# A change to a kernel

A Trainium2 kernel in Tile for eight cores. Each change is traced through the code before it is run; then its result is given, and at the end why.

## The inputs

From the reference program:

~~~python
D_MODEL = 1024
BATCH = 1
SEQ = 512
DEPTH = 2
CTX_LEN = 256
GRID_W = 64
RWKV_HEAD_DIM = 64
RWKV_DIM = D_MODEL
RWKV_HEADS = RWKV_DIM // RWKV_HEAD_DIM
DECAY_LORA = 64
ICLR_LORA = 64
GATE_LORA = 128
CONV_DIM = D_MODEL // 2
CONV_WIDTH = 31
SGU_DIM = D_MODEL // 2
SGU_GROUPS = 8
CHUNK = 128
D_FF = ((8 * D_MODEL // 3 + 255) // 256) * 256
N_BRANCH = 3
NORM_EPS = 1e-6
LN_EPS = 1e-5
GN_EPS = 64e-5
OFF_R = 0
OFF_K = OFF_R + RWKV_DIM
OFF_V = OFF_K + RWKV_DIM
OFF_WF = OFF_V + RWKV_DIM
OFF_WB = OFF_WF + DECAY_LORA
OFF_AF = OFF_WB + DECAY_LORA
OFF_AB = OFF_AF + ICLR_LORA
OFF_G = OFF_AB + ICLR_LORA
RWKV_COLS = OFF_G + GATE_LORA
OFF_CONV = RWKV_COLS
OFF_SGU = OFF_CONV + 2 * CONV_DIM
OFF_GATE = OFF_SGU + 2 * SGU_DIM
P_IN = OFF_GATE + N_BRANCH * D_MODEL
kernel_name = "hybrid_rwkv7_conformer_sgu_prefix_dit"
~~~

The reference program's inputs, by name, type and shape, before any split over the cores:

~~~text
x: bfloat16 [1, 512, 1024]
c: bfloat16 [1, 1024]
ctx: bfloat16 [1, 256, 1024]
c_ctx: bfloat16 [1024]
w_mod: bfloat16 [2, 1024, 6144]
b_mod: bfloat16 [2, 6144]
norm1_g: bfloat16 [2, 1024]
norm2_g: bfloat16 [2, 1024]
w_in: bfloat16 [2, 1024, 8576]
rwkv_shift: bfloat16 [2, 3, 3456]
rwkv_w0: bfloat16 [2, 2, 1024]
rwkv_w_up: bfloat16 [2, 2, 64, 1024]
rwkv_a0: bfloat16 [2, 2, 1024]
rwkv_a_up: bfloat16 [2, 2, 64, 1024]
rwkv_g_up: bfloat16 [2, 128, 1024]
rwkv_k_k: bfloat16 [2, 1024]
rwkv_k_a: bfloat16 [2, 1024]
rwkv_r_k: bfloat16 [2, 1024]
rwkv_gn_g: bfloat16 [2, 1024]
rwkv_gn_b: bfloat16 [2, 1024]
rwkv_out: bfloat16 [2, 1024, 1024]
conv_dw: bfloat16 [2, 31, 512]
conv_dw_b: bfloat16 [2, 512]
conv_ln_g: bfloat16 [2, 512]
conv_ln_b: bfloat16 [2, 512]
conv_out: bfloat16 [2, 512, 1024]
sgu_ln_g: bfloat16 [2, 512]
sgu_ln_b: bfloat16 [2, 512]
sgu_w: bfloat16 [2, 8, 128, 128]
sgu_b: bfloat16 [2, 8, 128]
sgu_out: bfloat16 [2, 512, 1024]
w_merge: bfloat16 [2, 1024, 1024]
ffn_w_in: bfloat16 [2, 1024, 5632]
ffn_w_out: bfloat16 [2, 2816, 1024]
final_norm_g: bfloat16 [1024]
~~~

## The kernel

This version passes the check below. Parts that the changes do not touch are left out, as marked.

~~~python
import ml_dtypes
import numpy as np
import concourse.bass as bass
from concourse import mybir
from concourse.masks import make_identity
AF = mybir.ActivationFunctionType
OP = mybir.AluOpType
F32 = mybir.dt.float32
BF = mybir.dt.bfloat16
I32 = mybir.dt.int32
ds = bass.ds
ALL = ("core_a", "core_b", "hbm")
GROUPS = [list(range(8))]
E05 = 0.6065306597126334
def input_shard_spec():
    return {
        "x": (None, ALL, None),
        "ctx": (None, ALL, None),
        "rwkv_w0": (None, None, ALL),
        "rwkv_w_up": (None, None, None, ALL),
        "rwkv_a0": (None, None, ALL),
        "rwkv_a_up": (None, None, None, ALL),
# ... lines 23 to 35 left out
def _dbg(name, ap):
    pass
def kernel(tc, ins, outs):
# ... lines 39 to 41 left out
    V, A, G, PE, SP = nc.vector, nc.scalar, nc.gpsimd, nc.tensor, nc.sync
    from contextlib import ExitStack
    es = ExitStack()
    with es:
# ... lines 46 to 51 left out
        def ps(tag, shape, dt=F32):
            return pp.tile(shape, dt, name="ps_" + tag, tag=tag)
        nosync = mybir.DependencyInfo(mybir.DependencyClass.NoSync, mybir.DependencyReason.DATA)
        def mmg(mms):
            first = None
            for o, lh, rh in mms:
                i = PE.matmul(o, lhsT=lh, rhs=rh, start=first is None, stop=True, skip_group_check=True)
                if first is None:
                    first = i
                else:
                    tc.add_manual_dep(i.ins, first.ins.name, nosync, reason="bank clear first")
            return i
        epst = cp.tile([128, 1], F32, name="epst")
        V.memset(epst[:], 64e-5)
        HC = 64.0 / 9
        def inv_sqrt(o, x):
            oi, xi = o.bitcast(I32), x.bitcast(I32)
            w = rp.tile([128, 96], F32, name="nw")[0:o.shape[0], 0:o.shape[1]]
            V.tensor_scalar(oi, xi, 1, None, OP.arith_shift_right)
            yield V.tensor_scalar(oi, oi, -1.0, 1597463007.0, OP.mult, OP.add)
            yield V.tensor_tensor(w, o, o, OP.mult)
            yield V.tensor_tensor(w, w, x, OP.mult)
            yield V.scalar_tensor_tensor(w, w, -10.0 / 3, w, OP.add, OP.mult)
            yield V.scalar_tensor_tensor(o, w, 5.0, o, OP.add, OP.mult)
        def newton(o, x):
            for _ in inv_sqrt(o, x):
                pass
        def rsq(o, i, e):
            x = rp.tile([128, 96], F32, name="nx")[0:o.shape[0], 0:o.shape[1]]
            V.tensor_scalar(x, i, e, HC, OP.add, OP.mult)
            newton(o, x)
        sync = mybir.DependencyInfo(mybir.DependencyClass.Sync, mybir.DependencyReason.DATA)
        def after(dmas, ins):
            for q in dmas:
                tc.add_manual_dep(q.ins, ins.ins.name, sync, reason="keep bulk loads off the exchanges")
        warm = cp.tile([128, 1], F32, name="warm")
        def preload(f, ins):
            with tc.issue_after(ins.ins):
                act(warm[:], epst[:], f)
        def keep_warm(n, ins, cols=512):
            t = ps("mm", [128, 512])
            first = None
            for _ in range(n):
                x_ = PE.matmul(t[:, 0:cols], lhsT=ones[:], rhs=smask[:].rearrange("p c t -> p (c t)")[:, 0:cols], start=True, stop=True)
                if first is None:
                    first = x_
                    after([x_], ins)
                else:
                    tc.add_manual_dep(x_.ins, first.ins.name, nosync, reason="in one run")
        def pad2(t):
            return t.rearrange("p h (a f) -> p (h a) f", a=2)[:, 0:4:3, :]
        def act(o, i, f, **k):
            return A.activation(o, i, f, **k)
        def collective(out_ap, in_ap, **pat):
            with tc.collective(replica_groups=GROUPS, shared_outs=[out_ap], sems=1) as cc:
                (recv,) = cc.sems
                inc = cc.remote_dma_broadcast_einops(out_ap, in_ap, remote_sem=recv, **pat)
                cc.wait_inc(recv, 16, acquire=[out_ap])
        def gather_h(o, i):
            cut = [(o[:, :, h * 4:h * 4 + 4, :].rearrange("p r k t -> p r (k t)"), i[:, h * 4:h * 4 + 4, :].rearrange("p k t -> p (k t)")) for h in range(2)]
            with tc.collective(replica_groups=GROUPS, shared_outs=[x[0] for x in cut], sems=2) as cc:
                for (d_, s_), sem in zip(cut, cc.sems):
                    cc.remote_dma_broadcast_einops(d_, s_, remote_sem=sem, repeat="R p f -> S p R f")
                for (d_, s_), sem in zip(cut, cc.sems):
                    cc.wait_inc(sem, 16, acquire=[d_])
        xin = ap.tile([96, 1024], BF, name="xin", tag="R1")
        SP.dma_start(out=xin[0:32, :], in_=ins["ctx"][0, :, :])
        SP.dma_start(out=xin[32:96, :], in_=ins["x"][0, :, :])
        crow = cp.tile([16, 128], BF, name="crow")
        SP.dma_start(out=crow[0:8, :], in_=ins["c"][0, :].rearrange("(k p) -> k p", p=128))
        SP.dma_start(out=crow[8:16, :], in_=ins["c_ctx"][:].rearrange("(k p) -> k p", p=128))
        wm = [wp.tile([128, 8, 6, 128], BF, name=f"wm{l}", tag=f"X{l}") for l in range(2)]
        def load_mod(l, j):
            return SP.dma_start(out=wm[l][:, :, j, :], in_=ins["w_mod"][l].rearrange("(k p) c -> p k c", p=128)[:, :, ds(j * 1024 + pid * 128, 128)])
        load_mod(0, 1)
        load_mod(0, 0)
        def load_layer(l, behind=None):
            W, q = {}, []
            src = ins["w_in"][l].rearrange("(k p) c -> p k c", p=128)
            t = wp.tile([128, 8, 816], BF, name=f"win{l}", tag="win")
            for i in range(3):
                q.append(SP.dma_start(out=t[:, :, 384 + i * 16:400 + i * 16], in_=src[:, :, ds(3072 + i * 128 + pid * 16, 16)]))
            for i in (1, 2, 0):
                q.append(SP.dma_start(out=t[:, :, i * 128:(i + 1) * 128], in_=src[:, :, ds(i * 1024 + pid * 128, 128)]))
            W["win"] = t
            if behind is not None:
                after(q[:3], behind[0])
# ... lines 139 to 141 left out
        def load_late(l, W):
            src, t, q = ins["w_in"][l].rearrange("(k p) c -> p k c", p=128), W["win"], []
            t2 = wp.tile([128, 8, 256], BF, name=f"wcs{l}", tag="wcs")
            for i, o in enumerate((3456, 4480, 3968, 4992)):
                q.append(SP.dma_start(out=t2[:, :, i * 64:(i + 1) * 64], in_=src[:, :, ds(o + pid * 64, 64)]))
            W["wcs"] = t2
            if l == 0:
                after(q, h0i)
            else:
                load_gates(l, W)
        def load_gates(l, W):
            src, t = ins["w_in"][l].rearrange("(k p) c -> p k c", p=128), W["win"]
            return [SP.dma_start(out=t[:, :, 432 + i * 128:432 + (i + 1) * 128], in_=src[:, :, ds(5504 + i * 1024 + pid * 128, 128)]) for i in range(3)]
        def load_out(l, W):
            q = []
            t = wp.tile([128, 8, 1024], BF, name=f"wcso{l}", tag="X1")
            q.append(SP.dma_start(out=t[:, 0:4, :], in_=ins["conv_out"][l].rearrange("(r p) d -> p r d", p=128)))
            q.append(SP.dma_start(out=t[:, 4:8, :], in_=ins["sgu_out"][l].rearrange("(r p) d -> p r d", p=128)))
            W["cso"] = t
            t = wp.tile([128, 8, 1024], BF, name=f"wro{l}", tag="X0")
            q.append(SP.dma_start(out=t[:], in_=ins["rwkv_out"][l].rearrange("(r p) d -> p r d", p=128)))
            W["ro"] = t
            return q
        def load_merge(l, W):
            t = wp.tile([128, 8, 1024], BF, name=f"wmg{l}", tag="X2")
            SP.dma_start(out=t[:], in_=ins["w_merge"][l].rearrange("(r p) d -> p r d", p=128))
            W["mg"] = t
        def load_ffn_in(l, W):
            t = wp.tile([128, 8, 704], BF, name=f"wfi{l}", tag="win")
            src = ins["ffn_w_in"][l].rearrange("(k p) c -> p k c", p=128)
            W["fi"] = t
            return [SP.dma_start(out=t[:, :, 0:352], in_=src[:, :, ds(pid * 352, 352)]),
                    SP.dma_start(out=t[:, :, 352:704], in_=src[:, :, ds(2816 + pid * 352, 352)])]
        def load_ffn_out(l, W, i):
            src = ins["ffn_w_out"][l].rearrange("(r q) d -> q r d", q=352)
            W.setdefault("fo", {})
            n = min(128, 352 - i * 128)
            t = wp.tile([128, 8, 1024], BF, name=f"wfo{l}_{i}", tag=("X1", "X0", "X2")[i])
            W["fo"][i] = t
            return SP.dma_start(out=t[0:n, :, :], in_=src[i * 128:i * 128 + n, :, :])
        brow = cp.tile([12, 128], BF, name="brow")
        for l in range(2):
            A.dma_start(out=brow[l * 6:l * 6 + 6, :], in_=ins["b_mod"][l].rearrange("(j c) -> j c", j=6)[:, ds(pid * 128, 128)])
        idb = cp.tile([128, 128], BF, name="idb")
        make_identity(nc, idb[:])
        ones = cp.tile([128, 128], BF, name="ones")
        V.memset(ones[:], 1.0 / 1024)
        smask = cp.tile([128, 6, 129], BF, name="smask")
        V.memset(smask[:], 1.0)
        V.memset(smask[:, :, 0:1], 0.0)
        xT = ap.tile([128, 8, 96], F32, name="xT")
        for hf in range(2):
            t = ps("mm", [128, 4, 96], BF)
            for k in range(4):
                PE.transpose(t[:, k, :], xin[:, (hf * 4 + k) * 128:(hf * 4 + k + 1) * 128], idb[0:96, 0:96])
            V.tensor_copy(xT[:, hf * 4:hf * 4 + 4, :], t[:])
        amod = cp.tile([128, 2, 2, 2, 8], F32, name="amod")
        hg = cp.tile([128, 2, 2, 8], F32, name="hg")
        def derive_amod(l, wh):
            for s in range(2):
                V.scalar_tensor_tensor(
                    amod[:, l, wh, s, :], modv(l, 1 + 3 * wh, s), 1.0,
                    pT[:, base["n1" if wh == 0 else "n2"] + l * 8:base["n1" if wh == 0 else "n2"] + l * 8 + 8],
                    OP.add, OP.mult)
        SL = ((0, 32, 1), (32, 96, 0))
        def rms_mod(dst, l, wh, final=False, plain=False, t0=0):
            n = 96 - t0
            sq = r1.tile([128, 8, 96], BF, name="sq", tag="ba")
            xa = r1.tile([128, 8, 96], F32, name="xa", tag="fa")
            t = ps("mm", [128, 96])
            for hf in range(2):
                ks = slice(hf * 4, hf * 4 + 4)
# ... lines 214 to 222 left out
            rstd = rp.tile([128, 96], F32, name="rstd", tag="rs")
# ... lines 224 to 238 left out
        csil = cp.tile([16, 128], BF, name="csil")
        preload(AF.Sigmoid, act(csil[:], crow[:], AF.Silu))
        t = ps("mm", [128, 16], BF)
        PE.transpose(t[:], csil[:], idb[0:16, 0:16])
        sc = cp.tile([128, 2, 8], BF, name="sc")
        V.tensor_copy(sc[:], t[:].rearrange("p (s k) -> p s k", s=2))
        def modulation(items, name):
            own = cp.tile([128, len(items), 2], F32, name="own" + name)
            full = cp.tile([128, 8, len(items), 2], F32, name="mod" + name)
            pm = ps("mm", [128, len(items), 2])
            for i, (l, j) in enumerate(items):
                for k in range(8):
                    PE.matmul(pm[:, i, :], lhsT=wm[l][:, k, j, :], rhs=sc[:, :, k], start=(k == 0), stop=(k == 7))
                yield None
            l, j = items[0]
            yield V.tensor_tensor(own[:], pm[:], bT[:, l * 6 + j:l * 6 + j + len(items)].unsqueeze(2).to_broadcast([128, len(items), 2]), OP.add)
            collective(full[:].rearrange("p r a b -> p r (a b)"), own[:].rearrange("p a b -> p (a b)"), repeat="R p f -> S p R f")
            for i, (l, j) in enumerate(items):
                mods[(l, j)] = (full, i)
        mods = {}
        bT = cp.tile([128, 12], F32, name="bT")
        t = ps("mm", [128, 12], BF)
        PE.transpose(t[:], brow[:], idb[0:12, 0:12])
        V.tensor_copy(bT[:], t[:])
        def modv(l, j, s, k=slice(0, 8)):
            full, i = mods[(l, j)]
            return full[:, k, i, s]
        one1 = cp.tile([1, 128], BF, name="one1")
        V.memset(one1[:], 1.0)
        oi = list(modulation([(0, 0), (0, 1)], "a"))[-1]
        hown0 = ap.tile([128, 8, 96], BF, name="hown", tag="hown")
        h0i = rms_mod(hown0, 0, 0, plain=True)
        H0 = ap.tile([128, 8, 8, 96], BF, name="H", tag="H")
        gather_h(H0, hown0)
        prow = cp.tile([128, 128], BF, name="prow")
        crw = cp.tile([128, 128], BF, name="crw")
# ... lines 275 to 278 left out
        def prows(name, src, n):
            base[name] = pos[0]
            (A if name in ("n1", "sh_k", "w0", "a0") else SP).dma_start(out=prow[pos[0]:pos[0] + n, :], in_=src)
            pos[0] += n
# ... lines 283 to 303 left out
        srow = cp.tile([1, 2, 64 + 64 + 128], BF, name="srow")
# ... lines 305 to 307 left out
        sguw = cp.tile([128, 2, 128], BF, name="sguw")
        SP.dma_start(out=sguw[:], in_=ins["sgu_w"].rearrange("l g p q -> p (l g) q"))
        wup = cp.tile([128, 2, 128], BF, name="wup")
        SP.dma_start(out=wup[:], in_=ins["rwkv_w_up"].rearrange("l d k c -> (d k) l c"))
        aup = cp.tile([128, 2, 128], BF, name="aup")
        SP.dma_start(out=aup[:], in_=ins["rwkv_a_up"].rearrange("l d k c -> (d k) l c"))
        gup = cp.tile([128, 2, 128], BF, name="gup")
        SP.dma_start(out=gup[:], in_=ins["rwkv_g_up"].rearrange("l k c -> k l c"))
        ones512 = cp.tile([128, 128], BF, name="ones512")
        V.memset(ones512[:], 1.0 / 512)
        bo = cp.tile([128, 128], BF, name="bo")
        bo64 = cp.tile([128, 128], BF, name="bo64")
# ... lines 320 to 324 left out
        cen = cp.tile([128, 128], BF, name="cen")
# ... lines 326 to 341 left out
        gmask = cp.tile([128, 2, 512], BF, name="gmask")
        lmask = cp.tile([128, 7, 256], BF, name="lmask")
        pT = cp.tile([128, 128], F32, name="pT")
        t = ps("mm", [128, 128], BF)
        PE.transpose(t[:], prow[:], idb[:])
        V.tensor_copy(pT[:], t[:])
        V.tensor_scalar(pT[:, base["clg"]:base["clg"] + 16], pT[:, base["clg"]:base["clg"] + 16], 0.5, None, OP.mult)
        def pc(name, i):
            return pT[:, base[name] + i:base[name] + i + 1]
        omka = cp.tile([128, 2], F32, name="omka")
        V.tensor_scalar(omka[:], pT[:, base["k_a"]:base["k_a"] + 2], -1.0, 1.0, OP.mult, OP.add)
        ork = cp.tile([128, 2, 128], BF, name="ork")
        for l in range(2):
            V.tensor_scalar(ork[:, l, :], bo[:], pc("r_k", l), None, OP.mult)
        cT = cp.tile([128, 96], F32, name="cT")
        idd = cp.tile([128, 64], BF, name="idd")
        dwd = cp.tile([128, 24, 64], BF, name="dwd")
        dwi = lambda l, j: j // 2 if l == 0 else 16 + (j - 8) // 2
        swT = cp.tile([128, 2, 128], BF, name="swT")
        lng = cp.tile([128, 2], F32, name="lng")
        sgb = cp.tile([128, 2, 128], F32, name="sgb")
        lbb = cp.tile([128, 2, 128], BF, name="lbb")
        def late_params():
            after([SP.dma_start(out=gmask[:], in_=nc.inline_tensor(gm.astype(ml_dtypes.bfloat16), name="gmaskc")[:]),
                   SP.dma_start(out=lmask[:], in_=nc.inline_tensor(lm.reshape(128, 7, 256).astype(ml_dtypes.bfloat16), name="lmaskc")[:])], hm)
            t = ps("mm", [128, 96], BF)
            PE.transpose(t[:], crw[0:96, :], idb[0:96, 0:96])
            V.tensor_copy(cT[:], t[:])
            V.tensor_tensor(idd[:], idb[:, 0:64], idb[:, 64:128], OP.add)
            for ll in range(2):
                for j in (range(0, 31, 2) if ll == 0 else range(8, 23, 2)):
                    G.tensor_scalar(dwd[:, dwi(ll, j), :], idd[:], cT[:, ll * 31 + j:ll * 31 + j + 1], 0.5, OP.mult, OP.mult)
        def sgu_params():
            V.memset(lbb[:], 0.0)
            for ll in range(2):
                t = ps("mm", [128, 128], BF)
                PE.transpose(t[:], sguw[:, ll, :], idb[:])
                A.copy(swT[:, ll, :], t[:])
                t = ps("mm", [128, 128])
                PE.matmul(t[:, 0:64], lhsT=one1[:], rhs=srow[:, ll, 0:64], start=True, stop=True)
                V.tensor_copy(lbb[:, ll, 64:128], t[:, 0:64])
                t = ps("mm", [128, 128])
                PE.matmul(t[:, 0:1], lhsT=srow[:, ll, 0:128], rhs=one1[:, 0:1], start=True, stop=True)
                V.tensor_copy(lng[:, ll:ll + 1], t[:, 0:1])
                t = ps("mm", [128, 128])
                PE.matmul(t[:], lhsT=lbb[:, ll, :], rhs=swT[:, ll, :], start=True, stop=False)
                PE.matmul(t[:], lhsT=one1[:], rhs=srow[:, ll, 128:256], start=False, stop=True)
                V.tensor_copy(sgb[:, ll, :], t[:])
        Wst = ap.tile([128, 2, 6, 128], BF, name="Wst")
        G.memset(Wst[:], 0.0)
        Vz = ap.tile([128, 6, 2, 128], BF, name="Vz")
        G.memset(Vz[:], 0.0)
        vbz = ap.tile([128, 6, 128], BF, name="vbz")
        G.memset(vbz[:], 0.0)
        Az = ap.tile([128, 3, 4, 128], BF, name="Az")
        G.memset(Az[:], 0.0)
        MVz = ap.tile([128, 3, 4, 128], BF, name="MVz")
        G.memset(MVz[:], 0.0)
        S1 = upadL = upadC = upadV = sbv = cs_u = None
        for l in range(2):
            last = l == 1
            W = W0 if l == 0 else load_layer(l)
            if l == 0:
                H = H0
# ... lines 406 to 414 left out
            else:
                hown = ap.tile([128, 8, 96], BF, name="hown", tag="hown")
                li = rms_mod(hown, l, 0)
                keep_warm(10, li)
                H = ap.tile([128, 8, 8, 96], BF, name="H", tag="H")
                gather_h(H, hown)
            _dbg(f"H{l}", H)
            projs, updma = [], None
            def proj(w, c0, m, seg, tag="mm"):
                n = 512 if seg == 1 else 256
                t = ps(tag, [m, 8, n // 8])
                a, b = (32, 96) if seg == 1 else (0, 32)
                for k in range(8):
                    pji = PE.matmul(t[:], lhsT=w[:, k, c0:c0 + m], rhs=H[:, :, k, a:b], start=(k == 0), stop=(k == 7))
                projs.append(pji)
                return t[:].rearrange("p r t -> p (r t)")
            load_late(l, W)
            win, wcs = W["win"], W["wcs"]
            SEG = ((0, 0, 256, 1), (1, 256, 768, 259))
            segs = (SEG[1],) if last else SEG
            la = 256 if last else 0
            def conv_sgu():
                nonlocal updma, S1, upadL, upadC, upadV, sbv, cs_u
                S1 = ap.tile([128, 4, 8, 96], BF, name="S1", tag="S1")
                upad = ap.tile([128, 1408], BF, name="upad", tag="upad")
# ... lines 440 to 445 left out
                sbv = ap.tile([128, 768], BF, name="sbv", tag="sbv")
                cs_u = ap.tile([128, 768], BF, name="cs_u", tag="cs_u")
                for seg, a, b, o in segs:
                    n = b - a
                    ta = proj(wcs, 0, 128, seg, "g")
                    tb = proj(wcs, 128, 128, seg, "g")
                    act(sbv[0:64, a:b], tb[0:64, :], AF.Tanh, scale=0.5)
                    A.copy(sbv[64:128, a:b], tb[64:128, :])
                    V.tensor_copy(cs_u[64:128, a:b], ta[64:128, :])
                    sb = sbv[0:64, a:b]
                    if seg == 0:
                        V.scalar_tensor_tensor(upadC[0:64, 15:271], sb, 1.0, ta[0:64, :], OP.add, OP.mult)
                    elif l == 0:
                        V.scalar_tensor_tensor(upadL[0:64, :, 15:79], sb.rearrange("p (r t) -> p r t", r=8), 1.0, ta[0:64, :].rearrange("p (r t) -> p r t", r=8), OP.add, OP.mult)
                    else:
                        V.scalar_tensor_tensor(upadV[0:64, 7:15, :], sb.rearrange("p (r t) -> p r t", r=8), 1.0, ta[0:64, :].rearrange("p (r t) -> p r t", r=8), OP.add, OP.mult)
                    if seg == 0:
                        SP.dma_start(out=upad[64:128, 752:1037], in_=upad[0:64, 753:1038])
                    elif l == 0:
                        updma = SP.dma_start(out=upad[64:128, 0:751], in_=upad[0:64, 1:752])
                    else:
                        SP.dma_start(out=upad[64:128, 0:1344], in_=upad[0:64, 64:1408])
            zs = {}
            for nm in ("l", "k", "v", "r"):
                c0 = {"r": 0, "k": 128, "v": 256, "l": 384}[nm]
                m = 48 if nm == "l" else 128
                skip = last and nm == "r"
                zp = rp.tile([128, 772], BF, name="zp")
                for c in (0, 257, 258, 771):
                    V.memset(zp[0:m, c:c + 1], 0.0)
                z = ap.tile([128, 768], BF, name="z_" + nm)
                if skip:
                    G.memset(z[:, 0:256], 0.0)
                for seg, a, b, o in SEG:
                    if skip and seg == 0:
                        continue
                    t = proj(win, c0, m, seg)
                    A.copy(zp[0:m, o:o + b - a], t)
                    n = b - a
                    t1 = rp.tile([128, 512], BF, name="t1")
                    t2 = rp.tile([128, 512], BF, name="t2")
                    sc3 = [pc("sh_" + nm, l * 3 + q)[0:m] for q in range(3)]
                    A.mul(t1[0:m, 0:n], t, sc3[1])
                    V.scalar_tensor_tensor(t2[0:m, 0:n], zp[0:m, o - 1:o - 1 + n], sc3[0], t1[0:m, 0:n], OP.mult, OP.add)
                    zfirst = V.scalar_tensor_tensor(z[0:m, a:b], zp[0:m, o + 1:o + 1 + n], sc3[2], t2[0:m, 0:n], OP.mult, OP.add)
                zs[nm] = z
                if nm == "l":
                    lo3 = ap.tile([128, 3, 768], BF, name="lo3")
                    collective(lo3[:], z[0:48, :], repeat="R (j p) f -> S (R p) j f", sizes={"j": 3})
                if nm == ("r", "k")[l]:
                    if l == 0:
                        with tc.issue_after(projs[-1].ins):
                            late_params()
                            conv_sgu()
                    else:
                        conv_sgu()
                if nm == "k":
                    zk_i = zfirst
            zr, zk, zv = zs["r"], zs["k"], zs["v"]
            _dbg(f"zk{l}", zk)
            th0 = lo3[:, 0, :]
            thi = act(th0, th0, AF.Tanh)
            if l == 0:
                after(load_gates(l, W), zk_i)
                after([load_mod(0, j) for j in range(2, 6)] + [load_mod(1, j) for j in range(6)], updma)
            sgs, avs = [], []
            for d in range(2):
                sg = r1.tile([128, 6, 129], F32, name="sg", tag="f" + "ac"[d])
                av = r1.tile([128, 768], BF, name="av", tag="b" + "ab"[d])
                V.memset(sg[:, :, 0:1], 0.0)
                for seg, a, b, o in SEG:
                    n = b - a
                    t = ps("x", [128, 512])
                    PE.matmul(t[:, 0:n], lhsT=wup[d * 64:(d + 1) * 64, l, :], rhs=th0[d * 64:(d + 1) * 64, a:b], start=True, stop=True)
                    act(sg[:, a // 128:b // 128, 1:129], t[:, 0:n].rearrange("p (c t) -> p c t", t=128), AF.Sigmoid, bias=pc("w0", l * 2 + d))
                    t = ps("x", [128, 512])
                    PE.matmul(t[:, 0:n], lhsT=aup[d * 64:(d + 1) * 64, l, :], rhs=lo3[d * 64:(d + 1) * 64, 1, a:b], start=True, stop=True)
                    lsig = act(av[:, a:b], t[:, 0:n], AF.Sigmoid, bias=pc("a0", l * 2 + d))
                sgs.append(sg)
                avs.append(av)
            gsig = lo3[:, 2, :]
            kx = ap.tile([128, 768], BF, name="kx", tag="kx")
            V.tensor_scalar(kx[:], zk[:], pc("k_k", l), None, OP.mult)
            ksq = r1.tile([128, 768], BF, name="ksq", tag="bc")
            act(ksq[:], kx[:], AF.Square)
            kk = ap.tile([128, 768], BF, name="kk", tag="kk")
            n12 = ps("x", [128, 6, 2])
            for c in range(6):
                PE.matmul(n12[:, c, :], lhsT=ksq[:, c * 128:(c + 1) * 128], rhs=bo[:, 0:128:64], start=True, stop=True)
            x12 = rp.tile([128, 12], F32, name="x12")
            V.tensor_scalar(x12[:], n12[:].rearrange("p c h -> p (c h)"), 1e-24, HC, OP.max, OP.mult)
            y12 = rp.tile([128, 12], F32, name="y12")
            newton(y12[:], x12[:])
            ye = r1.tile([128, 12, 64], BF, name="ye", tag="bd")
            gye = G.tensor_copy(ye[:], y12[:].unsqueeze(2).to_broadcast([128, 12, 64]))
            t = ps("x", [128, 768], BF)
            for c in range(6):
                PE.transpose(t[:, c * 128:(c + 1) * 128], ye[:, c * 2:c * 2 + 2, :].rearrange("p h f -> p (h f)"), idb[:])
            kki = V.tensor_tensor(kk[:], kx[:], t[:], OP.mult)
            _dbg(f"kk{l}", kk)
            if l == 0:
                with tc.issue_after(projs[-1].ins):
                    sgu_params()
            for c in range(6):
                t = ps("x", [128, 128], BF)
                PE.transpose(t[:], zv[:, c * 128:(c + 1) * 128], idb[:])
                A.copy(pad2(Vz[:, c]), t[:].rearrange("p (h f) -> p h f", h=2))
            D, exps = [], []
            big = wp.tile([128, 8192], BF, name="big", tag="X2")
            c6 = lambda x: x.rearrange("p (c t) -> p c t", c=6)
            for d in range(2):
                sg, av = sgs[d], avs[d]
                cf = r1.tile([128, 6, 129], F32, name="cf", tag="f" + "bd"[d])
                V.tensor_tensor_scan(cf[:].rearrange("p c t -> p (c t)"), smask[:].rearrange("p c t -> p (c t)"), sg[:].rearrange("p c t -> p (c t)"), 0.0, OP.mult, OP.add)
                mid = rp.tile([128, 6], F32, name="mid")
                V.tensor_copy(mid[:], cf[:, :, 64])
                g0 = rp.tile([128, 6], F32, name="g0")
                V.tensor_tensor(g0[:], cf[:, :, 128], mid[:], OP.subtract)
                gl = rp.tile([128, 6], F32, name="gl")
                order = [0, 1, 2, 3, 4, 5] if d == 0 else [1, 0, 5, 4, 3, 2]
                V.memset(gl[:], 0.0)
                if d == 0:
                    V.tensor_tensor(gl[:, 0:5], g0[:, 0:5], mid[:, 1:6], OP.add)
                else:
                    V.tensor_tensor(gl[:, 1:2], g0[:, 0:1], mid[:, 1:2], OP.add)
                    V.tensor_tensor(gl[:, 0:1], g0[:, 5:6], mid[:, 0:1], OP.add)
                    V.tensor_tensor(gl[:, 3:6], g0[:, 2:5], mid[:, 3:6], OP.add)
                gam = ap.tile([128, 6], F32, name=f"gam{d}")
                with tc.issue_after(lsig.ins):
                    act(gam[:], gl[:], AF.Exp, scale=-E05)
                V.tensor_tensor(cf[:], cf[:], mid[:].unsqueeze(2).to_broadcast([128, 6, 129]), OP.subtract)
                ex, inc = cf[:, :, 0:128], cf[:, :, 1:129]
                if d == 0:
                    ea = r1.tile([128, 6, 128], BF, name="ea", tag="bc")
                    eb = r1.tile([128, 6, 128], BF, name="eb", tag="bd")
                    er = r1.tile([128, 6, 128], BF, name="er", tag="be")
                else:
                    ea = rp.tile([128, 772], BF, name="zp")[:, 0:768].rearrange("p (c t) -> p c t", c=6)
                    eb = rp.tile([128, 772], BF, name="zp")[:, 0:768].rearrange("p (c t) -> p c t", c=6)
                    er = ap.tile([128, 8, 96], BF, name="er", tag="hown")[:].rearrange("p k t -> p (k t)").rearrange("p (c t) -> p c t", c=6)
                es_ = ExitStack()
                es_.enter_context(tc.issue_after(lsig.ins))
                if d == 0:
                    exps += [act(ea[:], ex, AF.Exp, scale=-E05), act(eb[:], inc, AF.Exp, scale=E05), act(er[:], inc, AF.Exp, scale=-E05)]
                else:
                    exps += [act(ea, inc, AF.Exp, scale=E05), act(eb, ex, AF.Exp, scale=-E05), act(er, ex, AF.Exp, scale=E05)]
                es_.close()
                AR = big[:, d * 1536:(d + 1) * 1536].rearrange("p (c a t) -> p c a t", c=6, a=2)
                BK = big[:, 3072 + d * 1536:3072 + (d + 1) * 1536].rearrange("p (a t) -> p a t", a=2)
                V.tensor_tensor(AR[:, :, 0, :], c6(kk[:]), ea if d else ea[:], OP.mult)
                V.tensor_tensor(AR[:, :, 1, :], c6(zr[:]), er if d else er[:], OP.mult)
                ebf = eb.rearrange("p c t -> p (c t)") if d else eb[:].rearrange("p c t -> p (c t)")
                kd = r1.tile([128, 768], BF, name="kd", tag="bf") if d == 0 else ap.tile([128, 768], BF, name="kd1", tag="z_l")
                E = G if d else V
                E.tensor_scalar(kd[:], av[:], pc("k_a", l), omka[:, l:l + 1], OP.mult, OP.add)
                E.tensor_tensor(kd[:], kd[:], zk[:], OP.mult)
                V.tensor_tensor(BK[:, 1, :], kd[:], ebf, OP.mult)
                V.tensor_tensor(av[:], av[:], kk[:], OP.mult)
                V.tensor_tensor(BK[:, 0, :], av[:], ebf, OP.mult)
                D.append((AR, BK, gam, order))
            def conv_taps():
                for seg, a, b, o in segs:
                    n = b - a
                    pcv = ps("p", [64, 8, n // 8])
                    taps = range(0, 31, 2) if not (last and seg == 1) else range(8, 23, 2)
                    for j in taps:
                        kp = 64 if j == taps[-1] else 128
                        if seg == 0:
                            rhs = upadC[0:kp, j:j + 256].rearrange("p (r t) -> p r t", r=8)
                        elif l == 0:
                            rhs = upadL[0:kp, :, j:j + 64]
                        else:
                            rhs = upadV[0:kp, j - 8:j, :]
                        cvi = PE.matmul(pcv[:], lhsT=dwd[0:kp, dwi(l, j), :], rhs=rhs, start=(j == taps[0]), stop=(j == taps[-1]))
                        if j == taps[-1]:
                            ta_, tb_ = (32, 96) if seg == 1 else (0, 32)
                            act(S1[0:64, 3, :, ta_:tb_], pcv[:], AF.Identity, bias=cT[0:64, 62 + l:63 + l])
            if l == 0:
                conv_taps()
            for seg, a, b, o in segs:
                ta_, tb_ = (32, 96) if seg == 1 else (0, 32)
                for j in range(3):
                    tg = proj(win, 432 + j * 128, 128, seg, "p")
                    act(S1[:, j, :, ta_:tb_], tg.rearrange("p (r t) -> p r t", r=8), AF.Tanh, scale=0.5)
            with ExitStack() as aft:
                for x_ in exps:
                    aft.enter_context(tc.issue_after(x_.ins))
                act(gsig[:, la:768], gsig[:, la:768], AF.Tanh, scale=0.5)
                G.tensor_scalar(gsig[:, la:768], gsig[:, la:768], 0.5, 0.5, OP.mult, OP.add)
                act(sbv[64:128, la:768], sbv[64:128, la:768], AF.Gelu_apprx_tanh)
                act(cs_u[64:128, la:768], cs_u[64:128, la:768], AF.Gelu_apprx_tanh)
            if last:
                conv_taps()
            tiles = list(range(2, 6)) if last else list(range(6))
            n0 = tiles[0]
            nt = 6 - n0
            st_own = ap.tile([128, 2, 6], F32, name="st_own")
            if last:
                V.memset(st_own[:, :, 0:2], 0.0)
            t = ps("mm", [128, 6, 64], BF)
            for n_ in tiles:
                PE.transpose(t[:, n_, :], sbv[64:128, n_ * 128:(n_ + 1) * 128], idb[64:128, 64:128])
            vg = ap.tile([128, 6, 64], F32, name="vg", tag="mT")
            vsq = r1.tile([128, 6, 64], F32, name="vsq", tag="fa")
            act(vsq[:, n0:6, :], t[:, n0:6, :], AF.Square)
            V.tensor_reduce(st_own[:, 0, n0:6], t[:, n0:6, :], mybir.AxisListType.X, OP.add)
            A.copy(vg[:, n0:6, :], t[:, n0:6, :])
            V.tensor_reduce(st_own[:, 1, n0:6], vsq[:, n0:6, :], mybir.AxisListType.X, OP.add)
            st_all = ap.tile([128, 8, 12], F32, name="st_all")
            collective(st_all[:], st_own[:].rearrange("p a b -> p (a b)"), repeat="R p f -> S p R f")
            if last:
                after(load_out(l, W), zfirst)
            else:
                mod_b = modulation([(0, j) for j in range(2, 6)] + [(1, j) for j in range(6)], "b")
            ut = ap.tile([128, 3, 4, 4, 128], BF, name="ut", tag="H")
            bk1 = ap.tile([128, 3, 2, 2, 128], BF, name="bk1", tag="ylo")
            def half(t2, par, lev):
                m = 1 << lev
                return t2.rearrange("p q (b a m) -> p q b a m", a=2, m=m)[:, :, :, par, :]
            def comp(t2, lev):
                return t2.rearrange("p q (b m) -> p q b m", m=1 << lev)
            def branch(hf, j, fn, nr=8):
                t = ps("mm", [128, 4, 96])
                for q in range(4):
                    for r in range(nr):
                        lh, rh = fn(r, (hf * 4 + q) * 128)
                        bri = PE.matmul(t[:, q, t0:96], lhsT=lh, rhs=rh, start=(r == 0), stop=(r == nr - 1))
                tm = rp.tile([128, 4, 96], F32, name="tm", tag="tm")
                V.scalar_tensor_tensor(tm[:, :, t0:96], R1[:, j, hf * 4:hf * 4 + 4, t0:96], 1.0, t[:, :, t0:96], OP.add, OP.mult)
                return tm[:, :, t0:96], bri
            def token_norm():
                n = 96 - t0
                cv = R1[0:64, 3, :, t0:96]
                pm_ = ps("mm", [128, 96])
                for r in range(8):
                    i_ = PE.matmul(pm_[:, t0:96], lhsT=ones512[0:64, :], rhs=cv[:, r, :], start=(r == 0), stop=(r == 7))
                yield [i_]
                cvc = r1.tile([128, 4, 96], F32, name="cvc", tag="fa")
                cvs = r1.tile([128, 4, 96], BF, name="cvs", tag="ba")
                for h in range(2):
                    hs = slice(h * 64, h * 64 + 64)
                    i_ = V.tensor_tensor(cvc[hs, :, t0:96], R1[0:64, 3, h:8:2, t0:96], pm_[hs, t0:96].unsqueeze(1).to_broadcast([64, 4, n]), OP.subtract)
                    G.tensor_copy(cact[hs, 4:8, t0:96], R1[64:128, 3, h:8:2, t0:96])
                yield [i_]
                cc_, cs_ = cvc[:, :, t0:96], cvs[:, :, t0:96]
                yield [act(cs_, cc_, AF.Square)]
                pv_ = ps("mm", [128, 96])
                for j in range(4):
                    i_ = PE.matmul(pv_[:, t0:96], lhsT=ones512[:], rhs=cvs[:, j, t0:96], start=(j == 0), stop=(j == 3))
                yield [i_]
                cl = rp.tile([128, 96], F32, name="cl", tag="rs")[:, t0:96]
                x = rp.tile([128, 96], F32, name="nx")[:, t0:96]
                yield [V.tensor_scalar(x, pv_[:, t0:96], 1e-5, HC, OP.add, OP.mult)]
                for i_ in inv_sqrt(cl, x):
                    yield [i_]
                yield [G.tensor_tensor(cc_, cc_, cl.unsqueeze(1).to_broadcast([128, 4, n]), OP.mult)]
                for j in range(4):
                    i_ = G.tensor_scalar(cvc[:, j, t0:96], cvc[:, j, t0:96], pc("clg", l * 4 + j), pc("clb", l * 4 + j), OP.mult, OP.add)
                yield [i_]
                yield [act(cs_, cc_, AF.Tanh)]
                yield [V.scalar_tensor_tensor(cact[:, 0:4, t0:96], cs_, 1.0, cc_, OP.add, OP.mult)]
                _dbg(f"cact{l}", cact)
            def gain_terms():
                for seg, a, b, o in segs:
                    n = b - a
                    m = ps("mm", [128, 512])
                    PE.matmul(m[:, 0:n], lhsT=gup[:, l, :], rhs=gsig[:, a:b], start=True, stop=True)
                    A.mul(P1[:, a:b], m[:, 0:n], pc("gn_g", l))
                    m2 = ps("mm", [128, 512])
                    PE.matmul(m2[:, 0:n], lhsT=ork[:, l, :], rhs=rk[:, a:b], start=True, stop=True)
                    bn = rp.tile([128, 512], BF, name="bn", tag="t2")
                    V.tensor_tensor(bn[:, 0:n], zv[:, a:b], m2[:, 0:n], OP.mult)
                    V.scalar_tensor_tensor(P2[:, a:b], bn[:, 0:n], pc("gn_b", l), m[:, 0:n], OP.add, OP.mult)
            def token_branches():
                for hf in range(2):
                    ks = slice(hf * 4, hf * 4 + 4)
                    tm, _ = branch(hf, 1, lambda r, d0: (W["cso"][:, r, d0:d0 + 128], cact[:, r, t0:96]), 4)
                    tm2, bri = branch(hf, 2, lambda r, d0: (W["cso"][:, 4 + r, d0:d0 + 128], cact[:, 4 + r, t0:96]), 4)
                    G.tensor_tensor(acc[:, ks, t0:96], tm, tm2, OP.add)
                return bri
            t0 = 32 if last else 0
            cact = r1.tile([128, 8, 96], BF, name="cact", tag="bb")
            rk = ap.tile([128, 768], BF, name="rk", tag="kx")
            G.tensor_tensor(rk[:], zr[:], zk[:], OP.mult)
            acc = r1.tile([128, 8, 96], F32, name="acc", tag="fd")
            P1 = ap.tile([128, 768], BF, name="P1", tag="kk")
            P2 = r1.tile([128, 768], BF, name="P2", tag="bf")
            ut2 = wp.tile([128, 3, 4, 4, 128], BF, name="ut2", tag="win")
            bk2 = wp.tile([128, 3, 2, 2, 128], BF, name="bk2", tag="wcs")
            az2 = big[:, 6144:7680].rearrange("p (u q t) -> p u q t", u=3, q=4)
            with tc.issue_after(gye.ins):
                G.memset(big[:, 6144:7680], 0.0)
            uts = [ut[:, u] for u in range(3)] + [ut2[:, u] for u in range(3)]
            azs = [Az[:, u] for u in range(3)] + [az2[:, u] for u in range(3)]
            bks = [bk1[:, u] for u in range(3)] + [bk2[:, u] for u in range(3)]
            tts = []
            wt = ps("p", [128, 512])
            if last:
                keep_warm(6, exps[4])
            for i in range(6):
                tt = rp.tile([128, 1088], BF, name="tt", bufs=6)
                tts.append(tt)
                td = [SP.dma_start(out=tt[:, 0:1024].rearrange("p (q t) -> p q t", q=8), in_=idb[:].unsqueeze(1).to_broadcast([128, 8, 128]))]
                if l == 0:
                    after(td, zfirst)
            def tokens(i, d):
                AR, BK, gam, order = D[d]
                c = order[i]
                cs = slice(c * 128, (c + 1) * 128)
                t = ps("x", [128, 3, 128], BF)
                PE.transpose(t[:, 0, :], AR[:, c, 0, :], idb[:])
                PE.transpose(t[:, 1, :], BK[:, 0, cs], idb[:])
                PE.transpose(t[:, 2, :], BK[:, 1, cs], idb[:])
                A.mul(pad2(azs[i][:, d * 2:d * 2 + 2, :]), t[:, 0, :].rearrange("p (h f) -> p h f", h=2), -1.0)
                A.copy(bks[i][:, d, :, :], t[:, 1:3, :])
            pairs = [(i, d) for i in range(6) for d in range(2)]
            for n_, (i, d) in enumerate(pairs):
                AR, BK, gam, order = D[d]
                c = order[i]
                cs = slice(c * 128, (c + 1) * 128)
                for h in range(2):
                    hs = slice(h * 64, (h + 1) * 64)
                    g = ps("g", [128, 512])
                    rhs = AR[hs, c, :, :].rearrange("p a t -> p (a t)")
                    gi = mmg([(g[:, 0:256], BK[hs, 0, cs], rhs), (g[:, 256:512], BK[hs, 1, cs], rhs)])
                    wc = 256 if n_ < 7 else 448
                    with tc.issue_after(gi.ins):
                        PE.matmul(wt[:, 0:wc], lhsT=ones[:], rhs=gmask[:, 0, 0:wc], start=True, stop=True)
                    V.tensor_tensor(uts[i][:, d * 2 + h, :, :].rearrange("p a t -> p (a t)"), g[:], gmask[:, d, :], OP.mult)
                if n_ >= 2:
                    tokens(*pairs[n_ - 2])
            for i, d in pairs[-2:]:
                tokens(i, d)
            st = ap.tile([128, 2, 6], F32, name="st")
            V.tensor_reduce(st[:].rearrange("p c n -> p (c n)"), st_all[:].rearrange("p r f -> p f r"), mybir.AxisListType.X, OP.add)
            mu = ap.tile([128, 6], F32, name="mu")
            V.tensor_scalar(mu[:], st[:, 0, :], 1.0 / 512, None, OP.mult)
            mu2 = ap.tile([128, 6], F32, name="mu2")
            V.scalar_tensor_tensor(mu2[:], mu[:], HC, mu[:], OP.mult, OP.mult)
            var = ap.tile([128, 6], F32, name="var")
            V.scalar_tensor_tensor(var[:], st[:, 1, :], HC / 512, mu2[:], OP.mult, OP.subtract)
            V.tensor_scalar(var[:], var[:], 0.0, 1e-5 * HC, OP.max, OP.add)
            rs6 = ap.tile([128, 6], F32, name="rs6")
            newton(rs6[:], var[:])
            for n_ in tiles:
                V.tensor_scalar(vbz[:, n_, 64:128], vg[:, n_, :], mu[:, n_:n_ + 1], rs6[:, n_:n_ + 1], OP.subtract, OP.mult)
            for na, nb in (((2, 6),) if last else ((2, 6), (0, 2))):
                k = nb - na
                t = ps("mm", [128, 4, 128])
                for n_ in range(na, nb):
                    PE.matmul(t[:, n_ - na, :], lhsT=vbz[:, n_, :], rhs=swT[:, l, :], start=True, stop=True)
                w = rp.tile([128, 512], BF, name="sgw", tag="t1")
                V.scalar_tensor_tensor(w[64:128, 0:k * 128].rearrange("p (n t) -> p n t", n=k), t[64:128, 0:k, :], lng[64:128, l:l + 1],
                                       sgb[64:128, l:l + 1, :].to_broadcast([64, k, 128]), OP.mult, OP.add)
                rr, ta_, tb_ = (8, 32, 96) if na else (8, 0, 32)
                V.tensor_tensor(S1[64:128, 3, :, ta_:tb_], w[64:128, 0:k * 128].rearrange("p (r t) -> p r t", r=8),
                                cs_u[64:128, na * 128:nb * 128].rearrange("p (r t) -> p r t", r=8), OP.mult)
            _dbg(f"S1{l}", S1)
            R1 = ap.tile([128, 4, 8, 96], BF, name="R1", tag="R1")
            collective(R1[:].rearrange("p j r t -> p j (r t)"), S1[:].rearrange("p j r t -> p j (r t)"), rearrange="R p j (S t) -> S p j (R t)")
            def tq(tt, par):
                return tt[:, par * 512:par * 512 + 512].rearrange("p (q t) -> p q t", q=4)
            def skew(t2, w, lev):
                m = 1 << lev
                x = t2[:, 0:2 * (w + m)].rearrange("p (d x) -> p d x", d=2)[:, :, 0:w]
                return x.rearrange("p d (e a m) -> p d e a m", a=2, m=m)[:, :, :, 0, :]
            xqs, xbs = {}, {}
            def lev_x(lev, i):
                m = 1 << lev
                tt, uti = tts[i], uts[i]
                if i < 3:
                    xb = rp.tile([128, 640], BF, name="xb", bufs=5)
                    V.tensor_copy(xb[:, 0:512].rearrange("p (q t) -> p q t", q=4), idb[:].unsqueeze(1).to_broadcast([128, 4, 128]))
                    xbs[i] = xb
                xb = xbs[i % 3]
                x = ps("x", [128, 4, 64])
                mmg([(comp(x[:], lev)[:, q], uti[:, q, 0, :], half(tq(tt, q // 2)[:, q:q + 1], q // 2, lev)[:, 0]) for q in range(4)])
                V.copy_predicated(skew(xb, 256, lev), lmask[:, lev, :].rearrange("p (d e m) -> p d e m", d=2, m=m).bitcast(mybir.dt.int16),
                                  x[:].rearrange("p q f -> p (q f)").rearrange("p (d e m) -> p d e m", d=2, m=m))
                xqs[(lev, i)] = xb[:, 0:512].rearrange("p (q t) -> p q t", q=4)
            def lev_p(lev, i):
                m = 1 << lev
                tt, xq = tts[i], xqs.pop((lev, i))
                T = [tq(tt, par) for par in range(2)]
                p = ps(("p", "g")[i % 2], [128, 2, 4, 64])
                mms = []
                for par in range(2):
                    for q in range(4):
                        d = q // 2
                        o = comp(p[:, par, :, :], lev)[:, q]
# ... lines 836 to 849 left out
            def pinned():
                st_ = ExitStack()
                for x_ in pins.values():
                    st_.enter_context(tc.issue_after(x_.ins))
                return st_
            def stage():
                with pinned():
                    got = next(stages, ())
                for x_ in got:
                    pins[x_.ins.engine] = x_
                return got
# ... lines 861 to 887 left out
            S2 = ap.tile([128, 8, 96], BF, name="S2", tag="sbv")
            if last:
                V.memset(S2[:, :, 0:32], 0.0)
            yb = r1.tile([128, 768], BF, name="yb", tag="bc")
            ysq = r1.tile([128, 768], BF, name="ysq", tag="bd")
            rv = r1.tile([128, 768], F32, name="rv", tag="fb")
            yn = r1.tile([128, 768], BF, name="yn", tag="be")
# ... lines 895 to 916 left out
            for i in range(6):
                tt = tts[i]
                for d in range(2):
# ... lines 920 to 933 left out
                    ez = rp.tile([128, 384], BF, name="ez", bufs=3)
# ... lines 935 to 962 left out
            with tc.issue_after(lln.ins):
                for seg, a, b, o in segs[::-1]:
                    gexp = act(rb[:, a:b], rv[:, a:b], AF.Exp, scale=-0.5)
            preload(AF.Silu, gexp)
            keep_warm(8, gexp)
            for seg, a, b, o in segs[::-1]:
                V.tensor_tensor(yn[:, a:b], yn[:, a:b], rb[:, a:b], OP.mult)
                ta_, tb_ = (32, 96) if seg == 1 else (0, 32)
                s2i = V.tensor_tensor(S2[:, :, ta_:tb_], yn[:, a:b].rearrange("p (r t) -> p r t", r=8), P2[:, a:b].rearrange("p (r t) -> p r t", r=8), OP.add)
            _dbg(f"S2{l}", S2)
            R2 = ap.tile([128, 8, 96], BF, name="R2", tag="cs_u")
            collective(R2[:].rearrange("p r t -> p (r t)"), S2[:].rearrange("p r t -> p (r t)"), rearrange="R p (S t) -> S p (R t)")
            mT = ap.tile([128, 8, 96], BF, name="mT", tag="mT")
# ... lines 976 to 981 left out
            def residual(wfn, gate):
                for hf in range(2):
                    t = wfn(hf)
                    for a, b, s in SL:
                        if a < t0:
                            continue
                        tm = rp.tile([128, 4, 64], F32, name="tmr", tag="tm")
                        V.tensor_tensor(tm[:, :, 0:b - a], t[:, :, a:b], gate(s)[:, hf * 4:hf * 4 + 4].unsqueeze(2).to_broadcast([128, 4, b - a]), OP.mult)
                        V.tensor_tensor(xT[:, hf * 4:hf * 4 + 4, a:b], xT[:, hf * 4:hf * 4 + 4, a:b], tm[:, :, 0:b - a], OP.add)
            def f_merge(hf):
                t = ps("mm", [128, 4, 96])
                for q in range(4):
                    for r in range(8):
                        PE.matmul(t[:, q, t0:96], lhsT=W["mg"][:, r, (hf * 4 + q) * 128:(hf * 4 + q + 1) * 128], rhs=mT[:, r, t0:96], start=(r == 0), stop=(r == 7))
                return t
            residual(f_merge, lambda s: hg[:, l, s, :])
            _dbg(f"xm{l}", xT)
            h2 = ap.tile([128, 8, 96], BF, name="h2", tag="hown")
# ... lines 1000 to 1003 left out
            H2 = ap.tile([128, 8, 8, 96], BF, name="H2", tag="H")
            gather_h(H2, h2)
            H = H2
            wfi = W["fi"]
            hid = ap.tile([128, 3, 8, 96], BF, name="hid", tag="S1")
            hr = ap.tile([128, 3, 8, 96], BF, name="hr", tag="R1")
# ... lines 1010 to 1012 left out
            for i in range(3):
                m = min(128, 352 - i * 128)
                for seg, a, b, o in segs:
                    n = b - a
                    tg = proj(wfi, i * 128, m, seg)
                    if i == 0 and seg == segs[0][0]:
                        after([load_ffn_out(l, W, j) for j in (1, 2)], projs[-1])
                    tu = proj(wfi, 352 + i * 128, m, seg, "x")
                    sg = rp.tile([128, 512], BF, name="sg", tag="tm")
                    sgi = act(sg[0:m, 0:n], tg, AF.Silu)
                    ta_, tb_ = (32, 96) if seg == 1 else (0, 32)
                    V.tensor_tensor(hid[0:m, i, :, ta_:tb_], sg[0:m, 0:n].rearrange("p (r t) -> p r t", r=8), tu.rearrange("p (r t) -> p r t", r=8), OP.mult)
                collective(hr[:, i].rearrange("p r t -> p (r t)"), hid[:, i].rearrange("p r t -> p (r t)"), rearrange="R p (S t) -> S p (R t)")
# ... lines 1026 to 1028 left out
            for i in range(3):
                m = min(128, 352 - i * 128)
                for hf in range(2):
                    for q in range(4):
                        d0 = (hf * 4 + q) * 128
                        for r in range(8):
# ... lines 1035 to 1038 left out
                            elif i == 0:
                                tc.add_manual_dep(x_.ins, first.ins.name, nosync, reason="bank clear first")
            residual(lambda hf: tf[hf], lambda s: modv(l, 5, s))
            _dbg(f"xf{l}", xT)
        fT = ap.tile([128, 8, 96], BF, name="fT", tag="hown")
        rms_mod(fT, 0, 0, final=True, t0=32)
        fo = ap.tile([64, 8, 128], BF, name="fo", tag="mT")
        every = wp.tile([64, 2, 8, 512], BF, name="every", tag="X0")
        ov = out[0, :, :].rearrange("(r p) d -> p r d", r=8)
        for hf in range(2):
            t = ps("mm", [64, 4, 128], BF)
            for k in range(4):
                PE.transpose(t[:, k, :], fT[:, hf * 4 + k, 32:96], idb[:])
# ... lines 1052 to 1055 left out
~~~

## The check

Each version is built for the chip and then run in the instruction-level simulator with its race detector on. The run must end, and the outputs must be finite and agree with the reference within bounds. A version can fail by a data race, a semaphore race, a deadlock, NaN or inf, wrong values, a read of memory that it has not written, or a refusal by the build. The simulator fills memory that was never written with NaN and refuses most reads of bytes that still belong to an earlier tile. Tile gives a tile its slot at its first write; tiles of one tag take their slots in the order in which the code first writes them, while other ready work may be reordered; a deadlock over slots is found when the kernel is built.

## Change 1, to the kernel above

~~~diff
--- before.py
+++ after.py
@@ -657,7 +657,7 @@
                 after(load_out(l, W), zfirst)
             else:
                 mod_b = modulation([(0, j) for j in range(2, 6)] + [(1, j) for j in range(6)], "b")
-            ut = ap.tile([128, 3, 4, 4, 128], BF, name="ut", tag="H")
+            ut = ap.tile([128, 3, 4, 4, 128], BF, name="ut")
             bk1 = ap.tile([128, 3, 2, 2, 128], BF, name="bk1", tag="ylo")
             def half(t2, par, lev):
                 m = 1 << lev
~~~

### Trace

1. The diff has one hunk. `ut = ap.tile([128, 3, 4, 4, 128], BF, name="ut", tag="H")` loses `tag="H"`, so its tag becomes `ut`. Touched are tag H of pool `ap` and a new tag `ut`. Shape, dtype, indices, PSUM banks and semaphores stay as they were.

2. Size of the new tag: 3 × 4 × 4 × 128 = 6,144 bf16 elements, or 12,288 bytes per partition. Tag H keeps `H0`, `H` and `H2`, each 8 × 8 × 96 × 2 = 12,288 bytes, so it does not shrink. Growth is one full slot of 12,288 bytes. Does it fit? The pool lines (46 to 51) are left out; the sum below takes one buffer for `ap`, `wp`, `cp` and `r1`.

3. `ap` before the change: R1 6144, xT 3072, hown 1536, H 12288, Wst 3072, Vz 3072, vbz 1536, Az 3072, MVz 3072, S1 6144, upad 2816, sbv 1536, cs_u 1536, four z tiles 6144, lo3 4608, kx 1536, kk 1536, mT 2048 (from `fo`), st_all 384, ylo at least 3072, and small statistics tiles 320 after 32-byte padding. Sum: 68,544 bytes.

4. `wp`: X0, X1 and X2 are each 8 × 1024 × 2 = 16,384, win is 8 × 816 × 2 = 13,056, wcs is 4,096. Sum: 66,304 bytes.

5. `cp`: the large ones are lmask 3584, dwd 3072, gmask 2048, smask 1568, srow 1024, sgb 1024 and mod-b 640. Fourteen tiles of 128 bf16 columns (crow, brow, idb, ones, csil, one1, prow, crw, ones512, bo, bo64, cen, plus sguw as two) give 3584. wup, aup, gup, pT, ork, swT and lbb give 3584. cT 384, amod 256, hg 128, idd 128, mod-a 128 and the small ones 352 finish it. Sum: 21,504 bytes.

6. `r1`: the four tags fa to fd hold `sg` or `cf` at 6 × 129 × 4 = 3096, padded to 3104, so 12,416. The six tags ba to bf at 1536 give 9,216. Sum: 21,632 bytes.

7. `rp`: `tt` with `bufs=6` is 6 × 2176 = 13,056; `xb` with `bufs=5` is 6,400; `ez` with `bufs=3` is 2,304. One copy of the rest (nw, nx, rs 1152, tm 1536, zp 1568, t1 and t2 2048, small ones 224) is 6,528. `ea` and `eb` for `d == 1` are two live `zp` tiles, which points to two buffers, so 13,056. Sum: 34,816 bytes.

8. Total before: 68,544 + 66,304 + 21,504 + 21,632 + 34,816 = 212,800. The Trainium skill's SBUF page gives 224 KiB active per partition less 16 KiB of DMA-descriptor scratch, or about 208 KiB (about 212,800 bytes). The printed tiles leave almost nothing. After the change the sum is 225,088, over by about 12,200. Even with a single buffer for the default `rp` tags it is 218,560, still over by about 5,700. Hidden tiles only add.

9. Could lifetimes rescue it? Each tag has its own slots, sized to its largest tile, and tag `ut` coexists with H while `ap` is open. The passing code borrows slots widely (`er` under `hown`, `kd1` under `z_l`, `ut2` under `win`), which agrees with a nearly full memory.

10. Would the data be right if it fitted? `V.tensor_tensor(uts[i][:, d * 2 + h, :, :]..., g[:], gmask[:, d, :], OP.mult)` writes 256 columns of a pair: for i=0, d=0, h=0 quarter 0; for i=1, d=1, h=0 quarter 2; for i=2, d=1, h=1 quarter 3, the last in `ut`. i=3 to 5 go to `ut2`. The operand `g[:]` is 512 wide, and the slice `[4, 128]` is also 512, so every element is filled before `lev_x` reads `uti[:, q, 0, :]`. Operands stay bf16 SBUF, which is legal.

11. Order: H in layer 0 is read by `proj` and next replaced by `H2`; dropping `ut` from between them removes only the wait of `ut` on those reads and of `H2` on the readers of `ut`. `H2` still waits for the readers of H, and layer 1's `ut` waits for layer 0's readers in the new slot. No cycle or race arises.

12. Weighing: values and ordering stay sound, but 12,288 bytes more do not fit in what is left. The remaining doubt is the unseen pool lines and the exact limit. The forecast is a refusal for lack of SBUF space when the build allocates.

Verdict before the run: the build refuses it (chance of passing: 8 in 100).

### Result

The version was refused by the build.

~~~text
ValueError: Not enough space for pool "rot1" with 21.125 kb per partition, max_allocated=0 in MemoryType.SB. There was 9.15625 kb per partition left
Pool allocated at kernel.py:50
~~~

## Why change 1 failed

Another version passed the same check. Against the failing version:

~~~diff
--- before.py
+++ after.py
@@ -625,7 +625,7 @@
             for seg, a, b, o in segs:
                 ta_, tb_ = (32, 96) if seg == 1 else (0, 32)
                 for j in range(3):
-                    tg = proj(win, 432 + j * 128, 128, seg, "p")
+                    tg = proj(win, 432 + j * 128, 128, seg, ("g", "mm", "p")[j])
                     act(S1[:, j, :, ta_:tb_], tg.rearrange("p (r t) -> p r t", r=8), AF.Tanh, scale=0.5)
             with ExitStack() as aft:
                 for x_ in exps:
@@ -657,7 +657,7 @@
                 after(load_out(l, W), zfirst)
             else:
                 mod_b = modulation([(0, j) for j in range(2, 6)] + [(1, j) for j in range(6)], "b")
-            ut = ap.tile([128, 3, 4, 4, 128], BF, name="ut")
+            ut = ap.tile([128, 3, 4, 4, 128], BF, name="ut", tag="H")
             bk1 = ap.tile([128, 3, 2, 2, 128], BF, name="bk1", tag="ylo")
             def half(t2, par, lev):
                 m = 1 << lev
~~~

The message reports missing SBUF space. `ut = ap.tile([128, 3, 4, 4, 128], BF, name="ut")` no longer names tag H, so `ut` gets a slot of its own under its `name`: 3 × 4 × 4 × 128 bf16 elements, 12,288 bytes per partition. Tag H does not shrink, because `H0`, `H` and `H2` still need 8 × 8 × 96 × 2 = 12,288 bytes. The deciding rule comes from the code and Tile's slot allocation: tiles of one tag share slots sized to the largest, and without `offset=` different tags of a pool never share.

The refused pool "rot1" needs 21.125 kb, or 21,632 bytes. That equals the sum of the printed `r1` tags, so `r1` is likely that pool. The message leaves 9.15625 kb, or 9,376 bytes, a shortage of 12,256. Removing the extra 12,288 bytes would leave 21,664 at that point, so this pool fits with 32 bytes to spare. It is refused for growth in another pool, `ap`.

`tag="H"` on `ut` removes the fault and cures it: the slot is lent to `ut` between `H` and `H2`. The new tags `("g", "mm", "p")[j]` in `proj` choose PSUM tiles and play no part in this SBUF shortage.

On a chip. The build refuses this version, so no program exists and nothing reaches a chip.

The trace in hindsight. Steps 2 to 8 decided it; their sums recount correctly, and step 6's 21,632 bytes equals the message's 21.125 kb. Step 8's overrun of about 12,200 is a printed-tile sum against an approximate limit; the message gives 12,256. Step 7's two buffers were inferred from `ea` and `eb`, two live `zp` tiles, and the result fits them.

Step 10 is false twice. "writes 256 columns of a pair": `uts[i][:, d * 2 + h, :, :]` has 4 × 128 = 512, as its own later words say. "Operands stay bf16 SBUF": `g = ps("g", [128, 512])` is fp32 in PSUM. Neither touches the cause. The doubt about pool lines and limit is settled as to the refusal.

To carry over. When a tile loses a shared tag, add its full slot, times its `bufs`, to the SBUF total, take off what the old tag shrinks, and compare the sum with the limit in bytes. The pool named in a refusal may be one that the change never touched.
